# A change to a kernel

A Trainium2 kernel in raw Bass. Each change is traced through the code before it is run; then its result is given, and at the end why.

## The inputs

From the reference program:

~~~python
D_MODEL = 1024
BATCH = 1
SEQ = 256
DEPTH = 2
CHUNK = 64
D_CONV = D_MODEL // 4
CONV_WIDTH = 31
SB_HEAD_DIM = 64
D_SB = D_MODEL // 2
N_SB_HEADS = D_SB // SB_HEAD_DIM
RET_HEAD_DIM = 64
D_RET = D_MODEL // 4
N_RET_HEADS = D_RET // RET_HEAD_DIM
D_MIX = D_CONV + D_SB + D_RET
D_IN_PROJ = 2 * D_CONV + 3 * D_SB + 4 * D_RET
D_FF = ((8 * D_MODEL // 3 + 127) // 128) * 128
Q_BLOCK = 128
ROPE_BASE = 10000.0
EPS = 1e-6
GRID_W = 64
CTX_LEN = 256
N_HEADS = 8
Q_LORA = 384
KV_LORA = 256
QK_NOPE = 64
QK_ROPE = 32
V_HEAD = 64
ATTN_SCALE = (QK_NOPE + QK_ROPE) ** -0.5
HY_WIDTH = 512
HY_EMB = 17
HY_FILTER_HIDDEN = 64
HY_DECAY_MIN = -math.log(1e-2) / 1.5
HY_DECAY_MAX = -math.log(1e-2) / 0.3
D_FF_2 = 2816
N_EXPERTS = 8
TOP_K = 2
N_DENSE = (DEPTH + 1) // 2
N_MOE = DEPTH // 2
KV_START = Q_LORA
HY_START = KV_START + KV_LORA + QK_ROPE
GATE_START = HY_START + 3 * HY_WIDTH
IN_COLS = GATE_START + 2 * D_MODEL
_drawn_inputs = setup_inputs
def setup_inputs(seed=0):
    out = dict(first_inputs(seed))
    for name, value in second_inputs(seed + 1).items():
        if name != "x":
            out[name + "_2"] = value
    return out
def setup_inputs(seed=0):
    import zlib
    import numpy as np
    out = dict(_drawn_inputs(seed))
    spreads = {}
    factors = {'ffn1_norm': 2.791,
     'conv_ln_g': 4.416,
     'conv_ln_b': 5.982,
     'ret_norm_g': 5.092,
     'ffn2_norm': 4.08,
     'ctx_2': 3.856,
     'norm1_g_2': 3.638,
     'norm2_g_2': 4.852,
     'q_norm_g_2': 8.0,
     'kv_norm_g_2': 8.0,
     'w_uk_2': 2.801,
     'hy_short_b_2': 4.221,
     'hy_b1_2': 8.0,
     'hy_b2_2': 5.566,
     'hy_freq_2': 8.0,
     'hy_decay_2': 4.145,
     'final_g_2': 2.843}
    for name, (base, spread) in spreads.items():
        noise = np.random.default_rng([zlib.crc32(name.encode()), seed]).standard_normal(out[name].shape)
        drawn = base * np.exp(spread * noise) if base else spread * noise
        out[name] = __import__('jax').numpy.asarray(drawn.astype(out[name].dtype))
    for name, factor in factors.items():
        out[name] = (out[name] * factor).astype(out[name].dtype)
    return out
~~~

## The kernel

This version passes the check below. Parts that the changes do not touch are left out, as marked.

~~~python
from contextlib import ExitStack
import math
import concourse.bass as bass
from concourse import mybir
import numpy as np
F32 = mybir.dt.float32
F32R = mybir.dt.float32r
ALU = mybir.AluOpType
ACT = mybir.ActivationFunctionType
AX = mybir.AxisListType
T = 256
D = 1024
# ... lines 13 to 24 left out
SPLIT = 6
# ... lines 26 to 69 left out
    def next(self, k):
        self.seen[k] += 1
        return self.base[k] + self.seen[k]
# ... lines 73 to 88 left out
def program(nc, A, out):
    with ExitStack() as ctx:
        def sb(name, shape, dt=F32):
            return ctx.enter_context(nc.sbuf_tensor(name, shape, dt))
        def sem(name):
            return ctx.enter_context(nc.semaphore(name))
# ... lines 95 to 98 left out
        S = nc.alloc_sbuf_tensor_at("scratch", [128, 2 * SPLIT * 1024], F32, offset=split_at)
# ... lines 100 to 136 left out
        rows = S[:, 0:640].rearrange("p (a b) -> p a b", b=128)
# ... lines 138 to 147 left out
        earlier = sb("earlier", [128, NE, NE])
        small = sb("small", [128, 64])
        epsc, onec, zeroc, halfc = (small[:, 40 + i:41 + i] for i in range(4))
        def m(a, n):
            return M[:, a * 256:(a + n) * 256].rearrange("p (n t) -> p n t", t=T)
        CA, CB = m(0, 2), m(2, 2)
        QK1 = m(4, 8)
        V1 = M[:, 12 * 256:16 * 256].rearrange("p (a n) -> p a n", a=2)
        QKR = m(16, 4)
        VR = M[:, 20 * 256:22 * 256].rearrange("p (a n) -> p a n", a=2)
        GR = m(22, 2)
        rcos = M[:, 24 * 256:25 * 256]
        rsin = M[:, 25 * 256:26 * 256]
        DR = M[:, 26 * 256:32 * 256].rearrange("p (h n) -> p h n", h=4)
        VP = M[:, 32 * 256:32 * 256 + 2 * 288].rearrange("p (i n) -> p i n", i=2)
        CY = m(36, 2)
        U = m(0, 12)
# ... lines 165 to 170 stand in the diff
                                  "dve_to_act", "dve_rows", "act_done", "dve_done", "dve_to_pool", "act_to_pool")}
        dve_rows = hs["dve_rows"]
        pe_to_act, pe_to_dve, act_to_pe, act_to_dve, dve_to_pe, dve_to_act, act_done, dve_done = (
            hs[n] for n in ("pe_to_act", "pe_to_dve", "act_to_pe", "act_to_dve", "dve_to_pe", "dve_to_act",
                            "act_done", "dve_done"))
        dve_to_pool, act_to_pool = hs["dve_to_pool"], hs["act_to_pool"]
        landed = [sem(f"landed{s}") for s in range(RAW)]
        weight_high = sem("weight_high")
        weight_split = sem("weight_split")
        weight_used = sem("weight_used")
        consts_in = sem("consts_in")
# ... lines 182 to 187 stand in the diff
            return (w[0:kt * 128, n0:n0 + n].rearrange("(k p) n -> p k n", p=128), kt, n)
        def ffn_units(wg, wu, u0, wd, riders=None):
            us = []
            for kind, f in (FFN if riders is None else FFN_MOD):
                if kind == "mod":
                    at = riders[1] + f // 4 * 512
                    us.append((riders[0][f % 4 * 256:(f % 4 + 1) * 256, at:at + 512].rearrange("(k p) n -> p k n", p=128),
                               2, 512))
                elif kind == "down":
                    us.append((wd[f * 128:(f + 1) * 128, :].rearrange("p (k n) -> p k n", k=KT), KT, 128))
                else:
                    us.append(cols(wg if kind == "gate" else wu, (u0 if kind == "up" else 0) + f * 128, 128))
            return us
        def item_units(wg, wu, wd):
            us = []
            for kind, g, j in ITEM:
                n = GROUPS[g]
# ... lines 205 to 217 left out
        def in2_units(l, full):
            w = A["w_in_2"][l]
            at = ([0, 128, 256] if full else []) + KV_UNITS + ([HY0 + 128 * i for i in range(12)] if full else [])
            return [cols(w, a, 128) for a in at]
        def qkv_units(l, full):
            us = [cols(A["w_uq_2"][l], h * 96, 96, 3) for h in range(8)] if full else []
            us += [cols(A["w_uk_2"][l], j * 128, 128, 2) for j in range(4)]
            return us + [cols(A["w_uv_2"][l], j * 128, 128, 2) for j in range(4)]
        def merge_units(l):
            us = []
            for n in range(KT):
                us += [cols(A["w_in_2"][l], GATE0 + n * 128, 128), cols(A["w_in_2"][l], GATE0 + D + n * 128, 128),
                       cols(A["w_br_attn_2"][l], n * 128, 128, 4), cols(A["w_br_hy_2"][l], n * 128, 128, 4)]
# ... lines 231 to 250 left out
        MIXES = (("c0", 0, True), ("x0", 0, True), ("c1", 1, False), ("x1", 1, True))
        places2, sizes2 = {}, {}
        at = Place(2 * one.u, [2 * y for y in one.land])
        for inst, l, full in MIXES:
            phases = [("ffx", FFU), ("ffc", FFU)] if inst == "c1" else []
            phases += [(inst + "in", 18 if full else 3), (inst + "qkv", 16 if full else 8)]
            phases += [(inst + "merge", 32), (inst + "out", KT)] if full else []
# ... lines 258 to 275 left out
        for l in range(2):
            at = 0
            for k in ("ffn1_norm", "mix_norm", "ffn2_norm", "conv_b", "conv_ln_g", "conv_ln_b", "ret_norm_g"):
                at = row(l, at, vec(A[k][l]))
            at = row(l, at, A["conv_w"][l].rearrange("w (a b) -> (w a) b", b=128))
            assert at == 94
            row(2, 48 * l, vec(A["b_mod_2"][l]))
        at = 0
        for k in ("norm1_g_2", "norm2_g_2", "q_norm_g_2", "kv_norm_g_2", "hy_short_b_2", "hy_bias_2"):
            for l in range(2):
                at = row(3, at, vec(A[k][l]))
        for k in (A["final_norm"], A["final_g_2"], A["c_2"][0], A["c_ctx_2"]):
# ... lines 288 to 290 left out
        for l in range(2):
            at = row(4, at, A["hy_short_w_2"][l].rearrange("w (a b) -> (w a) b", b=128))
# ... lines 293 to 296 left out
        def _(sp):
# ... lines 298 to 306 left out
            sp.dma_start(ident[:, :], A["k_ident"]).then_inc(vectors_in, 16)
            for i, name in enumerate(("x", "ctx_2")):
                sp.dma_start(S[:, TOKENS + i * 2048:TOKENS + (i + 1) * 2048].rearrange("p (a d) -> p a d", a=2),
                             A[name][0].rearrange("(a p) d -> p a d", p=128)).then_inc(vectors_in, 16)
            for dst, src in vectors[:HALF_V]:
                sp.dma_start(dst, src).then_inc(vectors_in, 16)
            with sp.Fori(0, 2) as l:
                p = places1(l)
                w1, w2 = lay(A["ffn1_w_in"], l), lay(A["ffn1_w_out"], l)
                wm = lay(A["w_mod_2"], l)
                stream(ffn_units(w1, w1, FF, w2, (wm, 0)), p["ffn1"], FF1)
                w1, w2 = lay(A["mix_w_in"], l), lay(A["mix_w_out"], l)
                stream([cols(w1, n * 128, 128) for n in range(IN1)], p["in"], FF1)
                stream([cols(w2, n * 128, 128) for n in range(KT)], p["out"], IN1)
                w1, w2 = lay(A["ffn2_w_in"], l), lay(A["ffn2_w_out"], l)
                stream(ffn_units(w1, w1, FF, w2, (wm, MODH * 128)), p["ffn2"], KT)
            before = FF1
            def phase(name, units):
                nonlocal before
# ... lines 326 to 328 left out
            for inst, l, full in MIXES:
                if inst == "c1":
                    for nm in ("ffx", "ffc"):
                        phase(nm, ffn_units(A["ffn_w_gate_2"][0], A["ffn_w_up_2"][0], 0, A["ffn_w_down_2"][0]))
                phase(inst + "in", in2_units(l, full))
                phase(inst + "qkv", qkv_units(l, full))
                if full:
                    phase(inst + "merge", merge_units(l))
                    phase(inst + "out", [cols(A["w_out_2"][l], n * 128, 128) for n in range(KT)])
            sp.wait_ge(weight_split, OFF + moe_at.u)
            sp.wait_ge(plan_ready, 1)
            with sp.Fori(0, sp.value_load(plan[0:1, 32:33], min_val=1, max_val=ITEMS)) as i:
                e = sp.value_load(plan[0:1, bass.ds(i + 16, 1)], min_val=0, max_val=NE - 1)
                wg, wu, wd = (lay(A[k].rearrange("o e k n -> (o e) k n"), e)
                              for k in ("moe_w_gate_2", "moe_w_up_2", "moe_w_down_2"))
                stream(item_units(wg, wu, wd), place_moe(i), FFU)
        NT = 10
        @block.gpsimd
        def _(pool):
            heard = Heard("pool", hs)
            def const(dst, src):
                pool.dma_start(dst, src).then_inc(consts_in, 16)
            for dst, name in CONSTS:
                const(dst, A[name])
            const(rt[:, :, :], A["moe_router_2"][0].rearrange("(k p) e -> p k e", p=128))
# ... lines 354 to 359 stand in the diff
                                      (12032, 2, A["k_negt"]),
                                      (10370, 1, A["hy_freq_2"][l].rearrange("(a b) -> a b", b=1)),
# ... lines 362 to 367 stand in the diff
            pool.wait_ge(stored, 32)
        def bank(h):
            return W[:, h, :] if h < 4 else ACC[:, 2 * (h - 4):2 * (h - 4) + 2, :].rearrange("p a t -> p (a t)")
        SZ, SE, SN, SW = (S[:, i * 3072:(i + 1) * 3072].rearrange("p (h n) -> p h n", h=8) for i in range(4))
        fc, fsn, fs0 = (S[:, i * 512:(i + 1) * 512].rearrange("p (a f) -> p a f", a=2) for i in range(3))
        fcn = S[:, 1536:1792].rearrange("p (a f) -> p a f", a=2)
        ginv = S[:, 1792:2816].rearrange("p (f t) -> p f t", f=4)
        KF = S[:, 2816:5376].rearrange("p (f n) -> p f n", f=5)
        HH = S[:, 5888:7936].rearrange("p (a s n) -> p a s n", a=2, s=2)
        DECAY = S[:, 7936:8960]
        HSUM = S[:, 7936:8960].rearrange("p (a n) -> p a n", a=2)
        w3 = S[0:64, 8960:9984]
        ENV = S[:, 9984:12032].rearrange("p (a s n) -> p a s n", a=2, s=2)
        w1s, w2s, zs = S[0:17, 9984:10048], S[0:64, 10048:10112], S[0:17, 10112:10368]
        fq, b1c, b2c = (S[0:64, c:c + 1] for c in (10370, 10371, 10372))
        negt = S[:, 12032:12034]
        u_s, k_s, s_s = (S[0:64, c:c + 256] for c in (5888, 6144, 6400))
        ZT = S[:, 9984:11008].rearrange("p (a n) -> p a n", a=2)
        YF = S[:, 7936:9984].rearrange("p (f n) -> p f n", f=4)
        TMP = S[:, 11008:12032].rearrange("p (a n) -> p a n", a=2)
        P2 = S[:, 2816:3840].rearrange("p (a n) -> p a n", a=2)
        PT2 = S[:, 3840:4864].rearrange("p (a n) -> p a n", a=2)
        ROT = S[:, 4864:5376].rearrange("p (a t) -> p a t", a=2)
# ... lines 391 to 402 left out
        def _(pe):
# ... lines 404 to 473 left out
            def stick_scores(q, k):
                for h in range(8):
                    b, qh, kh = bank(h), q(h), k(h)
# ... lines 477 to 484 left out
            def mix1(p):
# ... lines 486 to 494 left out
                for h in range(8):
                    b = bank(h)
# ... lines 497 to 501 left out
                values(8, V1, SW, bank)
                pe.wait_ge(act_to_pe, heard.next("act_to_pe"))
                for h in range(4):
                    q, k = QKR[side(h), h // 2, :], QKR[side(h), 2 + h // 2, :]
                    f32(bank(h)[:, 0:256], k[:, 0:128], q)
                    last = f32(bank(h)[:, 256:384], k[:, 128:256], q[:, 128:256])
                last.then_inc(pe_to_dve, 1)
                pe.wait_ge(dve_to_pe, heard.next("dve_to_pe"))
                values(4, VR, SE, lambda h: bank(4 + h))
# ... lines 511 to 524 left out
            def attention(KN):
                nk = KN // 128
                for i in range(16 + 2):
                    if i < 16:
                        h, j = i // 2, i % 2
                        f32(W[:, i % 2, 0:KN], TT[0:96, h, j * 128:(j + 1) * 128], KTt[:, h, 0:KN]
                            ).then_inc(pe_to_dve, 1)
                    if 1 <= i <= 16:
                        pe.wait_ge(dve_to_pe, heard.next("dve_to_pe"))
                        for a in range(nk):
                            last = nc.tensor.transpose(W[:, 2 + (i - 1) % 2, a * 128:(a + 1) * 128],
                                                       P2[:, (i - 1) % 2, a * 128:(a + 1) * 128], ident[:, :])
                        last.then_inc(pe_to_act, 1)
                    if i >= 2:
                        pe.wait_ge(act_to_pe, heard.next("act_to_pe"))
                        h = (i - 2) // 2
                        for a in range(nk):
                            last = f32(ACC[0:64, 2 * (i % 2), 0:128], V2[:, a, h * 64:(h + 1) * 64],
# ... lines 543 to 552 stand in the diff
                pe.wait_ge(act_to_pe, heard.next("act_to_pe"))
                for a in range(2):
                    for c in range(2):
                        last = f32(W[:, 2 * a + c, :], s_s[:, a * 128:(a + 1) * 128], w3[:, c * 512:(c + 1) * 512])
                last.then_inc(pe_to_dve, 1)
                pe.wait_ge(act_to_pe, heard.next("act_to_pe"))
                for c in range(4):
                    for n in range(4):
                        last = f32(W[:, 0, c:c + 1], ENV[:, n // 2, n % 2, c * 128:(c + 1) * 128], ones[:, 0:1],
                                   n == 0, n == 3)
                last.then_inc(pe_to_dve, 1)
                pe.wait_ge(dve_to_pe, heard.next("dve_to_pe"))
                for f in range(5):
                    table = (fc, fc, fs0, fs0, fcn)[f]
                    o = W[:, 1, :] if f == 4 else bank(4 + f)
# ... lines 568 to 573 stand in the diff
                                                   ident[:, :])
                last.then_inc(pe_to_act, 1)
                pe.wait_ge(act_to_pe, heard.next("act_to_pe"))
                for f in range(4):
                    for a in range(2):
                        last = f32(bank(4 + f), (fc, fsn)[f // 2][:, a, f % 2 * 128:f % 2 * 128 + 128], ZT[:, a, :],
                                   a == 0, a == 1)
                last.then_inc(pe_to_dve, 1)
                pe.wait_ge(dve_to_pe, heard.next("dve_to_pe"))
                for c in range(4):
                    for f in range(4):
                        last = f32(W[:, c, 0:T], YF[:, f, c * 128:(c + 1) * 128], ginv[:, f, :], f == 0, f == 3)
                last.then_inc(pe_to_dve, 1)
            def mix2(inst, full):
                x = inst[0] == "x"
                norm()
                linear(places2[inst + "in"], IN2(full), lambda n: (Hhi, Hlo), to_in2(full), by_tile=True)
                for i in range(2 if x else 1):
                    last = f32(W[0:96, 1 + i, 0:T], selk[:, i, :], PQ[:, 5, :])
                last.then_inc(pe_to_dve, 1)
                for kt in ([3] if full else []) + [2]:
                    norm(kt)
                for _ in range(5 if full else 2):
                    pe.wait_ge(dve_to_pe, heard.next("dve_to_pe"))
                linear(places2[inst + "qkv"], QKV(full),
                       lambda n: (Ghi, Glo) if full and n < 8 else (Ghi[:, 3:5, :], Glo[:, 3:5, :]),
                       lambda n: "act", token_major=tuple(range(12 if full else 4, 16 if full else 8)))
                if not full:
                    return
                if x:
                    for h in range(8):
                        last = f32(W[0:96, h // 2, h % 2 * T:h % 2 * T + T], perm96[:, :], TT[0:96, h, :])
# ... lines 606 to 612 stand in the diff
                pe.wait_ge(dve_to_pe, heard.next("dve_to_pe"))
                linear(places2[inst + "out"], [(KT, 128)] * KT, lambda n: (Hhi, Hlo), lambda n: "act")
            def gather(tok):
                for k in range(KT):
                    for a in range(2):
                        last = mm(GP[:, k, :], tok[:, a, k * 128:(k + 1) * 128], sel[:, a, :], start=a == 0, stop=a == 1,
                                  skip_group_check=True)
                last.then_inc(pe_to_act, 1)
            def scatter(r):
                for d in range(4):
                    for y in (Yhi, Ylo):
                        at = (4 * r + d) * 128
                        last = mm(ACC[:, 4 + d, :], y[:, at:at + 128], selT[:, :], start=y is Yhi, stop=y is Ylo,
                                  skip_group_check=True)
                last.then_inc(pe_to_dve, 1)
            def turn(g):
                pe.wait_ge(dve_to_pe, heard.next("dve_to_pe"))
# ... lines 630 to 685 left out
            for k in range(KT):
                for a in range(2):
                    src = TOKENS + a * D + k * 128
                    last = nc.tensor.transpose(ACC[:, k, a * 128:(a + 1) * 128], S[:, src:src + 128], ident[:, :])
# ... lines 690 to 694 left out
            for k in range(KT):
                for a in range(2):
                    src = TOKENS + 2048 + a * D + k * 128
                    last = nc.tensor.transpose(W[:, k // 2, k % 2 * T + a * 128:k % 2 * T + a * 128 + 128],
                                               S[:, src:src + 128], ident[:, :])
# ... lines 700 to 713 left out
            for inst, l, full in MIXES:
                if inst == "c1":
# ... lines 716 to 718 left out
                mix2(inst, full)
# ... lines 720 to 777 left out
        def _(act):
# ... lines 779 to 783 left out
            def tell(name):
                A_(small[0:1, 50:51], small[0:1, 51:52], ACT.Copy)
                act.drain().then_inc(hs[name], 1)
            def split_units(p, units):
                def one_unit(n, size):
# ... lines 789 to 791 left out
                    A_(whi[:, sl, 0:w], raw[:, s, 0:w], ACT.Copy).then_inc(weight_high, 1)
# ... lines 793 to 815 left out
            def hidden(p, order):
                N = len(order)
                at = AT[N]
                def one_unit(n, w):
# ... lines 820 to 822 left out
                    A_(whi[:, sl, 0:w], raw[:, s, 0:w], ACT.Copy).then_inc(weight_high, 1)
                def high(f):
# ... lines 825 to 827 left out
                    A_(hhi[:, f % 2, 0:T], hd[:, f % 3, 0:T], ACT.Copy).then_inc(act_to_dve, 1)
# ... lines 829 to 842 left out
            def mix1(p):
                def evac(n, b):
                    if n < 2:
                        return A_(CA[:, n, :], b[:, 0:T], ACT.Copy)
                    if n < 4:
                        return A_(CB[:, n - 2, :], b[:, 0:T], ACT.Sigmoid)
                    if n < 12:
                        return A_(QK1[:, n - 4, :], b[:, 0:T], ACT.Copy)
                    if n < 16:
                        return A_(V1[:, :, (n - 12) * 128:(n - 11) * 128], b[:, 0:T].rearrange("p (a n) -> p a n", a=2), ACT.Copy)
                    if n < 20:
                        return A_(QKR[:, n - 16, :], b[:, 0:T], ACT.Copy)
                    if n < 22:
                        return A_(VR[:, :, (n - 20) * 128:(n - 19) * 128], b[:, 0:T].rearrange("p (a n) -> p a n", a=2), ACT.Copy)
# ... lines 857 to 866 left out
                for h in range(8):
                    A_(SZ[:, h, :], bank(h)[:, 0:384], ACT.Copy, scale=0.125)
# ... lines 869 to 877 left out
                for h in range(8):
                    A_(TT[h % 2 * 64:h % 2 * 64 + 64, 2 + h // 2, :], bank(h)[0:64, 0:T], ACT.Copy)
                tell("act_to_pe")
                act.wait_ge(pe_to_act, heard.next("pe_to_act"))
                for h in range(4):
                    A_(TT[h % 2 * 64:h % 2 * 64 + 64, 6 + h // 2, :], bank(4 + h)[0:64, 0:T], ACT.Copy)
# ... lines 884 to 897 left out
                act.wait_ge(act_done, heard.next("act_done"))
                split_x(TT, 0, Hhi, 0, 8)
                out_and_square(p["out"], X)
            def out_and_square(p, res):
                def evac(n, b):
                    act.wait_ge(dve_to_act, heard.next("dve_to_act"))
                    return A_(TT[:, n, :], res[:, n, :], ACT.Square)
                linear(p, [(KT, 128)] * KT, lambda n: "act", evac)
            def split_x(src, a, dst, b, n):
                A_(dst[:, b:b + n, :], src[:, a:a + n, :], ACT.Copy).then_inc(act_to_dve, 1)
            def attention(KN):
                for i in range(17):
                    if i < 16:
                        act.wait_ge(dve_to_act, heard.next("dve_to_act"))
                        c = i % 2 * 4
                        A_(P2[:, i % 2, 0:KN], W[:, i % 2, 0:KN], ACT.Exp, bias=small[:, c:c + 1], scale=SCALE,
                           accum_out=small[:, c + 1:c + 2]).then_inc(act_to_dve, 1)
# ... lines 915 to 921 stand in the diff
                act.wait_ge(dve_to_act, heard.next("dve_to_act"))
                link(A_(DECAY, DECAY, ACT.Abs))
                for a in range(2):
                    A_(ENV[:, a, :, :].rearrange("p s n -> p (s n)"), DECAY, ACT.Exp, scale=negt[:, a:a + 1])
# ... lines 926 to 936 stand in the diff
                t0 = T if x else 0
                norm(X if x else C, shift=lambda k: MOD[:, l, k, st:st + 1], dst=Hhi)
                def evac_in(n, b):
                    return A_(PQ[:, n if full else n + 3, :], b[:, 0:T], ACT.Copy)
                linear(places2[inst + "in"], IN2(full), to_in2(full), evac_in)
                tell("act_done")
                act.wait_ge(act_done, heard.next("act_done"))
                if full:
                    norm(PQ, 3, dst=Ghi, after="self")
                norm(PQ[:, 3:5, :], 2, dst=Ghi, at=3, after="one" if full else "self")
                def evac_qkv(n, b):
                    if full and n < 8:
                        return A_(TT[0:96, n, :], b[0:96, 0:T], ACT.Copy)
                    n -= 8 if full else 0
                    if n < 4:
                        A_(KTt[0:64, 2 * n, t0:t0 + T], b[0:64, 0:T], ACT.Copy)
                        return A_(KTt[0:64, 2 * n + 1, t0:t0 + T], b[64:128, 0:T], ACT.Copy)
                    n -= 4
                    return A_(V2[:, t0 // 128:t0 // 128 + 2, n * 128:(n + 1) * 128],
                              b[:, 0:T].rearrange("p (a n) -> p a n", a=2), ACT.Copy)
                linear(places2[inst + "qkv"], QKV(full), lambda n: "act", evac_qkv)
# ... lines 958 to 964 stand in the diff
                def evac_merge(n, b):
                    j, w = n // 4, n % 4
                    return A_(PQ[:, (4, 2)[j % 2] + w, :], b[:, 0:T], ACT.Sigmoid)
                p = places2[inst + "merge"]
                upto = split_units(p, [a * b for a, b in MERGE])
                upto(LEAD)
                for n in range(len(MERGE)):
                    upto(n + 1 + LEAD)
                    if to_merge(n) == "act":
                        act.wait_ge(weight_used, OFF + p.u + n + 1)
                        evac_merge(n, W[:, n % 4, :]).then_inc(act_to_pe, 1)
                        if n % 4 == 1:
                            tell("act_to_dve")
                act.wait_ge(dve_to_act, heard.next("dve_to_act"))
                split_x(TT, 0, Hhi, 0, 8)
                out_and_square(places2[inst + "out"], X if x else C)
                if not x:
                    tell("act_done")
                    act.wait_ge(act_done, heard.next("act_done"))
            def split_rows():
                act.wait_ge(dve_to_act, heard.next("dve_to_act"))
                A_(Yhi[:, :], Y, ACT.Copy).then_inc(act_to_dve, 1)
            def item(p):
                at = {x: n for n, x in enumerate(ITEM)}
                def one_unit(n, w):
# ... lines 990 to 992 left out
                    A_(whi[:, sl, 0:w], raw[:, s, 0:w], ACT.Copy).then_inc(weight_high, 1)
                def high(g):
                    act.wait_ge(pe_to_act, heard.next("pe_to_act"))
                    A_(hgi[:, g % 2, 0:GROUPS[g]], W[:, 2 * (g % 2), 0:GROUPS[g]], ACT.Copy).then_inc(act_to_dve, 1)
# ... lines 997 to 999 left out
                for g in range(NG):
# ... lines 1001 to 1006 left out
                    if g == 3:
                        upto(n + SPLIT + 1)
                        act.wait_ge(pe_to_act, heard.next("pe_to_act"))
                        A_(now[:, 4:5], ACC[:, 6, 0:1], ACT.Copy)
                        A_(selT[:, :], ACC[:, 4, :], ACT.Copy)
# ... lines 1012 to 1015 left out
                A_(Hhi[:, :, 0:128], GP, ACT.Copy).then_inc(act_to_pe, 1)
# ... lines 1017 to 1019 left out
                A_(Hlo[:, :, 0:128], GP, ACT.Copy).then_inc(act_to_pe, 1)
# ... lines 1021 to 1023 left out
            for b in range(4):
                A_(X[:, 2 * b:2 * b + 2, :], ACC[:, 2 * b:2 * b + 2, :], ACT.Copy)
# ... lines 1026 to 1028 left out
            A_(CS4[:, :, 0:2], CS[:, :, :], ACT.Copy).then_inc(act_to_dve, 1)
            act.wait_ge(pe_to_act, heard.next("pe_to_act"))
            for b in range(4):
                A_(C[:, 2 * b:2 * b + 2, :], W[:, b, :].rearrange("p (k t) -> p k t", k=2), ACT.Copy)
# ... lines 1033 to 1046 left out
            for inst, l, full in MIXES:
                if inst == "c1":
# ... lines 1049 to 1052 left out
                mix2(inst, full, l)
# ... lines 1054 to 1056 left out
            for o, dst in ((W, TOKhi), (ACC, TOKlo)):
                act.wait_ge(pe_to_act, heard.next("pe_to_act"))
                for b in range(4):
                    A_(dst[:, b // 2, b % 2 * 512:b % 2 * 512 + 512],
                       W[:, b, :] if o is W else ACC[:, 2 * b:2 * b + 2, :].rearrange("p k t -> p (k t)"), ACT.Copy)
            tell("act_to_pe")
            for dst in (Hhi, Hlo):
                act.wait_ge(pe_to_act, heard.next("pe_to_act"))
                A_(dst[:, :, 0:128], GP, ACT.Copy).then_inc(act_to_pe, 1)
# ... lines 1066 to 1073 left out
            for a in range(2):
                act.wait_ge(pe_to_act, heard.next("pe_to_act"))
                for b in range(2):
                    A_(S[:, a * 1024 + b * 512:a * 1024 + b * 512 + 512], W[:, 2 * a + b, :], ACT.Copy)
                tell("act_to_pool")
        @block.vector
        def _(dve):
# ... lines 1081 to 1085 left out
            def tell(name):
                V.memset(small[0:1, 48:49], 0.0)
                dve.drain().then_inc(hs[name], 1)
            def settle():
                tell("dve_done")
                dve.wait_ge(dve_done, heard.next("dve_done"))
# ... lines 1092 to 1108 left out
            def norm(src, gain, kt=KT, shift=None, hi=None, lo=None, at=0, to=None, told=False):
# ... lines 1110 to 1124 left out
                if hi is None:
                    settle()
# ... lines 1127 to 1177 left out
            def mix1(p):
# ... lines 1179 to 1182 left out
                def conv(n):
# ... lines 1184 to 1186 left out
                    if n >= 4:
                        for j, i in taps[4 * (n - 4):4 * (n - 3)]:
# ... lines 1189 to 1193 left out
                            if i == 1:
                                settle()
# ... lines 1196 to 1206 left out
                for h in range(8):
                    V.tensor_tensor(SW[:, h, :], SZ[:, h, :], bank(h)[:, 0:384], ALU.subtract)
# ... lines 1209 to 1212 left out
                for h in range(4):
                    V.tensor_tensor(SE[:, h, :], bank(h)[:, 0:384], DR[:, h, :], ALU.mult)
# ... lines 1215 to 1225 left out
                settle()
# ... lines 1227 to 1240 left out
                        V.tensor_scalar(small[:, c:c + 1], small[:, c + 2:c + 3], -SCALE, None, ALU.mult
                                        ).then_inc(dve_to_act, 1)
                    if i >= 2:
                        dve.wait_ge(pe_to_dve, heard.next("pe_to_dve"))
                        h, j = (i - 2) // 2, i % 2
                        V.tensor_copy(OA[h % 2 * 64:h % 2 * 64 + 64, h // 2, j * 128:(j + 1) * 128],
                                      ACC[0:64, 2 * (i % 2), 0:128])
                    if i < 16:
                        dve.wait_ge(act_to_dve, heard.next("act_to_dve"))
                        link(V.reciprocal(small[:, c + 3:c + 4], small[:, c + 1:c + 2]))
                        V.tensor_scalar(P2[:, i % 2, 0:KN], P2[:, i % 2, 0:KN], small[:, c + 3:c + 4], None, ALU.mult
                                        ).then_inc(dve_to_pe, 1)
            tables = 0
            def sine_argument(b, o):
                link(V.tensor_scalar(u_s, o, b, fq, ALU.add, ALU.mult))
                link(V.tensor_scalar(k_s, u_s, 1.0 / (2 * math.pi), ROUND, ALU.mult, ALU.add))
                link(V.tensor_scalar(k_s, k_s, ROUND, None, ALU.subtract))
# ... lines 1258 to 1268 stand in the diff
                sine_argument(b2c, W[0:64, 1, 0:T])
                dve.wait_ge(pe_to_dve, heard.next("pe_to_dve"))
                tell("dve_to_act")
                dve.wait_ge(act_to_dve, heard.next("act_to_dve"))
                for a in range(2):
                    for s in range(2):
                        V.tensor_tensor(HH[:, a, s, :], W[:, 2 * a + s, :], ENV[:, a, s, :], ALU.mult)
                settle()
                link(V.memset(HH[0:1, 0, 1, :], 0.0))
                tell("dve_to_act")
                dve.wait_ge(pe_to_dve, heard.next("pe_to_dve"))
                V.reciprocal(rn, W[:, 0, 0:4])
# ... lines 1281 to 1286 stand in the diff
                    kr, ki, ka = KF[:, f, :], KF[:, 2 + f, :], KF[:, 4 if f == 0 else 1, :]
                    V.tensor_tensor(YF[:, f, :], zr, kr, ALU.mult)
                    V.tensor_tensor(TMP[:, 0, :], zi, ki, ALU.mult)
                    V.tensor_tensor(YF[:, 2 + f, :], zr, ki, ALU.mult)
                    V.tensor_tensor(TMP[:, 1, :], zi, ka, ALU.mult)
                    settle()
                    V.tensor_tensor(YF[:, f, :], YF[:, f, :], TMP[:, 0, :], ALU.subtract)
                    V.tensor_tensor(YF[:, 2 + f, :], YF[:, 2 + f, :], TMP[:, 1, :], ALU.add)
                    settle()
                tell("dve_to_pe")
                for c in range(4):
                    bias = PV[:, 3, 66 + 4 * l + c:67 + 4 * l + c]
                    V.tensor_scalar(U[:, c, :], U[:, c, :], bias, None, ALU.mult)
                settle()
                dve.wait_ge(pe_to_dve, heard.next("pe_to_dve"))
                for c in range(4):
                    V.scalar_tensor_tensor(U[:, 4 + c, :], W[:, c, 0:T], rn[:, c:c + 1], U[:, c, :], ALU.mult, ALU.add)
                settle()
                V.tensor_tensor(U[:, 4:8, :], U[:, 4:8, :], U[:, 8:12, :], ALU.mult)
                settle()
            def mix2(inst, full, l):
                x = inst[0] == "x"
# ... lines 1309 to 1320 left out
                linear(places2[inst + "in"], IN2(full), to_in2(full), evac_in)
                settle()
# ... lines 1323 to 1327 left out
                    link(V.tensor_tensor(ROT[64:96, 1, :], W[64:96, 2, 0:T], msin[64:96, :], ALU.mult))
                    link(V.tensor_tensor(ROT[64:96, 0, :], ROT[64:96, 0, :], ROT[64:96, 1, :], ALU.add))
                else:
                    link(V.tensor_copy(ROT[64:96, 0, :], W[64:96, 1, 0:T]))
                V.tensor_copy(KTt[64:96, :, t0:t0 + T], ROT[64:96, 0, :].unsqueeze(1).broadcast_to([32, 8, T]))
                if full:
                    norm(PQ, lambda k: PV[:, 3, 32 + 3 * l + k:33 + 3 * l + k], 3, hi=Ghi, lo=Glo, told=True)
                norm(PQ[:, 3:5, :], lambda k: PV[:, 3, 38 + 2 * l + k:39 + 2 * l + k], 2, hi=Ghi, lo=Glo, at=3, told=not full)
                linear(places2[inst + "qkv"], QKV(full), lambda n: "act", None)
                if not full:
                    return
                dve.wait_ge(weight_used, OFF + places2[inst + "qkv"].u + sizes2[inst + "qkv"])
                tell("dve_to_pool")
                if x:
                    dve.wait_ge(pe_to_dve, heard.next("pe_to_dve"))
                    for h in range(8):
                        rotate(TT[0:96, h, :], TT[0:96, h, :], W[0:96, h // 2, h % 2 * T:h % 2 * T + T], mcos[:, :],
# ... lines 1345 to 1351 stand in the diff
                def evac_merge(n, b):
                    j = n // 4
                    if n % 4 == 2:
                        dve.wait_ge(act_to_dve, heard.next("act_to_dve"))
                        V.tensor_tensor(TT[:, j, :], PQ[:, (4, 2)[j % 2], :], b[:, 0:T], ALU.mult
                                        ).then_inc(dve_to_pe, 1)
                    else:
                        V.tensor_tensor(PQ[:, j % 2, :], PQ[:, (4, 2)[j % 2] + 1, :], b[:, 0:T], ALU.mult
                                        ).then_inc(dve_to_pe, 1)
                        settle()
                        V.tensor_tensor(TT[:, j, :], TT[:, j, :], PQ[:, j % 2, :], ALU.add)
                linear(places2[inst + "merge"], MERGE, to_merge, evac_merge)
                tell("dve_to_act")
                split_lo(TT, 0, Hhi, Hlo, 0, 8).then_inc(dve_to_pe, 1)
                def evac_out(n, b):
                    V.scalar_tensor_tensor(res[:, n, :], b[:, 0:T], MOD[:, l, 16 + n, st:st + 1], res[:, n, :],
                                           ALU.mult, ALU.add).then_inc(dve_to_act, 1)
                linear(places2[inst + "out"], [(KT, 128)] * KT, lambda n: "dve", evac_out)
# ... lines 1370 to 1431 left out
            settle()
            dve.wait_ge(act_to_dve, heard.next("act_to_dve"))
            V.tensor_tensor(CS4[:, :, 2:4], CS[:, :, :], CS4[:, :, 0:2].bitcast(F32), ALU.subtract)
            settle()
            with dve.Fori(0, 2) as l:
# ... lines 1437 to 1448 left out
                settle()
# ... lines 1450 to 1455 left out
            settle()
            norm(X, lambda k: PV[:, 3, 74 + k:75 + k], to=X)
            for inst, l, full in MIXES:
                if inst == "c1":
                    for name, st, res in (("ffx", 0, X), ("ffc", 1, C)):
# ... lines 1461 to 1463 left out
                        settle()
                mix2(inst, full, l)
# ... lines 1466 to 1479 left out
            settle()
# ... lines 1481 to 1503 left out
            settle()
# ... lines 1505 to 1523 left out
            with dve.Fori(0, n_items) as i:
                heard.enter("items", i)
                item(place_moe(i), i)
                settle()
# ... lines 1528 to 1533 left out
            settle()
            norm(X, lambda k: PV[:, 3, 82 + k:83 + k])
            tell("dve_to_pe")
def tables():
# ... lines 1538 to 1586 left out
    got = dict(k_plan=plan, k_ident=ident, k_tri=tri, k_blk=blk, k_perm64=perm64, k_perm96=perm96, k_selk=selk, k_mask=mask,
               k_mcos=mcos, k_msin=msin, k_ret=ret, k_decay=decay.reshape(128, -1), k_dft=dft, k_hyz=hyz,
               k_negt=-tl.reshape(2, 128).T, k_earlier=earlier)
    return {k: np.ascontiguousarray(v, dtype=f) for k, v in got.items()}
def kernel(**inputs):
# ... lines 1592 to 1594 left out
    arrays, A = {}, {}
    for name, a in [*inputs.items(), *tables().items()]:
        a = np.ascontiguousarray(a)
        arrays[f"in_{name}"] = a
        A[name] = nc.dram_tensor(f"in_{name}", a.shape, mybir.dt.from_np(a.dtype), kind="ExternalInput").ap()
    out = nc.dram_tensor("out_0", (1, T, D), F32, kind="ExternalOutput").ap()
    nc.disable_value_cache = True
    program(nc, A, out)
    r = run_bass_kernel_spmd(nc, [arrays], core_ids=[0])
    return r.results[0]["out_0"]
~~~

## The check

Each version is built for the chip and then run in the instruction-level simulator with its race detector on. The run must end, and the outputs must be finite and agree with the reference within bounds. A version can fail by a data race, a semaphore race, a deadlock, NaN or inf, wrong values, a read of memory that it has not written, or a refusal by the build. The simulator fills memory that was never written with NaN and refuses most reads of bytes that still belong to an earlier tile.

## Change 1, to the kernel above

~~~diff
--- before.py
+++ after.py
@@ -165,6 +165,7 @@
         PQ = m(12, 6)
         KTt = M[0:96, 18 * 256:34 * 256].rearrange("p (h n) -> p h n", h=8)
         V2 = M[:, 34 * 256:42 * 256].rearrange("p (a n) -> p a n", a=4)
+        kept = nc.dram_tensor("kept", (128, 5 * 512), F32).ap()
         ACC = ctx.enter_context(nc.psum_tensor("ACC", [128, KT, T], F32))
         W = ctx.enter_context(nc.psum_tensor("W", [128, 4, 512], F32))
         hs = {n: sem(n) for n in ("pe_to_act", "pe_to_dve", "act_to_pe", "act_to_dve", "dve_to_pe",
@@ -182,6 +183,7 @@
         vectors_in = sem("vectors_in")
         table_in = sem("table_in")
         stored = sem("stored")
+        kept_out = sem("kept_out")
         plan_ready = sem("plan_ready")
         block = ctx.enter_context(nc.Block())
         def cols(w, n0, n, kt=KT):
@@ -354,6 +356,12 @@
             for inst, l, full in MIXES:
                 if full:
                     pool.wait_ge(dve_to_pool, heard.next("dve_to_pool"))
+                    if inst == "x0":
+                        pool.dma_start(S[:, 0:2816], A["k_dft"]).then_inc(table_in, 16)
+                        pool.wait_ge(dve_to_pool, heard.next("dve_to_pool"))
+                        pool.wait_ge(kept_out, 16)
+                        pool.dma_start(S[:, 2816:5376], kept).then_inc(table_in, 16)
+                        continue
                     for a, n, src in ((0, 2816, A["k_dft"]), (8960, 1024, A["hy_w3_2"][l]),
                                       (7936, 1024, A["hy_decay_2"][l].rearrange("a b -> (a b)").partition_broadcast(128)),
                                       (9984, 64, A["hy_w1_2"][l]), (10048, 64, A["hy_w2_2"][l]), (10112, 256, A["k_hyz"]),
@@ -362,6 +370,9 @@
                                       (10371, 1, A["hy_b1_2"][l].rearrange("(a b) -> a b", b=1)),
                                       (10372, 1, A["hy_b2_2"][l].rearrange("(a b) -> a b", b=1))):
                         pool.dma_start(S[0:src.shape[0], a:a + n], src).then_inc(table_in, 16)
+                    if inst == "c0":
+                        pool.wait_ge(act_to_pool, heard.next("act_to_pool"))
+                        pool.dma_start(kept, S[:, 2816:5376]).then_inc(kept_out, 16)
             for a in range(2):
                 pool.wait_ge(act_to_pool, heard.next("act_to_pool"))
                 pool.dma_start(out[0, a * 128:(a + 1) * 128, :], S[:, a * 1024:(a + 1) * 1024]).then_inc(stored, 16)
@@ -543,10 +554,7 @@
                                        PT2[:, i % 2, a * 128:(a + 1) * 128], a == 0, a == nk - 1)
                         last.then_inc(pe_to_dve, 1)
             tables = 0
-            def hyena():
-                nonlocal tables
-                tables += NT
-                pe.wait_ge(table_in, 16 * tables)
+            def hyena_filter():
                 f32(W[0:64, 0, 0:T], w1s, zs).then_inc(pe_to_dve, 1)
                 pe.wait_ge(act_to_pe, heard.next("act_to_pe"))
                 f32(W[0:64, 1, 0:T], w2s, s_s).then_inc(pe_to_dve, 1)
@@ -568,6 +576,15 @@
                     for a in range(2):
                         last = f32(o, table[:, a, f % 2 * 128:f % 2 * 128 + 128],
                                    HSUM[:, a, :] if f in (0, 1, 4) else HH[:, a, 0, :], a == 0, a == 1)
+            def hyena(again):
+                nonlocal tables
+                tables += 1 if again else NT
+                pe.wait_ge(table_in, 16 * tables)
+                if again:
+                    tables += 1
+                    pe.wait_ge(dve_to_pe, heard.next("dve_to_pe"))
+                else:
+                    hyena_filter()
                 for i in range(4):
                     for a in range(2):
                         last = nc.tensor.transpose(W[:, 2 + a, i * 128:(i + 1) * 128], U[:, i, a * 128:(a + 1) * 128],
@@ -606,7 +623,7 @@
                     last.then_inc(pe_to_dve, 1)
                     pe.wait_ge(dve_to_pe, heard.next("dve_to_pe"))
                 attention(512 if x else 256)
-                hyena()
+                hyena(inst == "x0")
                 pe.wait_ge(dve_to_pe, heard.next("dve_to_pe"))
                 linear(places2[inst + "merge"], MERGE,
                        lambda n: ((Hhi, Hlo), (Hhi, Hlo), (Ghi, Glo), (Ghi[:, 4:8, :], Glo[:, 4:8, :]))[n % 4], to_merge)
@@ -915,7 +932,7 @@
                     if i >= 1:
                         act.wait_ge(pe_to_act, heard.next("pe_to_act"))
                         A_(PT2[:, (i - 1) % 2, 0:KN], W[:, 2 + (i - 1) % 2, 0:KN], ACT.Copy).then_inc(act_to_pe, 1)
-            def hyena():
+            def hyena_filter():
                 for _ in range(2):
                     act.wait_ge(dve_to_act, heard.next("dve_to_act"))
                     A_(s_s, u_s, ACT.Sin).then_inc(act_to_pe, 1)
@@ -926,11 +943,18 @@
                 tell("act_to_dve")
                 act.wait_ge(dve_to_act, heard.next("dve_to_act"))
                 A_(ENV[:, :, :, :], HH[:, :, :, :], ACT.Abs).then_inc(act_to_pe, 1)
+            def hyena(inst):
+                if inst != "x0":
+                    hyena_filter()
                 act.wait_ge(pe_to_act, heard.next("pe_to_act"))
-                for f in range(5):
-                    A_(KF[:, f, :], W[:, 1, :] if f == 4 else bank(4 + f), ACT.Copy)
+                if inst != "x0":
+                    for f in range(5):
+                        A_(KF[:, f, :], W[:, 1, :] if f == 4 else bank(4 + f), ACT.Copy)
                 A_(ZT[:, :, :], W[:, 2:4, :], ACT.Copy)
                 tell("act_to_pe")
+                if inst == "c0":
+                    tell("act_to_pool")
+                    act.wait_ge(kept_out, 16)
             def mix2(inst, full, l):
                 x = inst[0] == "x"
                 st = 0 if x else 1
@@ -958,7 +982,7 @@
                 if not full:
                     return
                 attention(512 if x else 256)
-                hyena()
+                hyena(inst)
                 act.wait_ge(dve_to_act, heard.next("dve_to_act"))
                 split_x(PQ, 0, Ghi, 0, 4)
                 split_x(U, 4, Ghi, 4, 4)
@@ -1258,11 +1282,7 @@
                 link(V.scalar_tensor_tensor(u_s, k_s, -TWO_PI_HI, u_s, ALU.mult, ALU.add))
                 link(V.scalar_tensor_tensor(u_s, k_s, -TWO_PI_LO, u_s, ALU.mult, ALU.add))
                 V.tensor_scalar(u_s, u_s, PI_BELOW, -PI_BELOW, ALU.min, ALU.max).then_inc(dve_to_act, 1)
-            def hyena(l):
-                nonlocal tables
-                settle()
-                tables += NT
-                dve.wait_ge(table_in, 16 * tables)
+            def hyena_filter():
                 dve.wait_ge(pe_to_dve, heard.next("pe_to_dve"))
                 sine_argument(b1c, W[0:64, 0, 0:T])
                 dve.wait_ge(pe_to_dve, heard.next("pe_to_dve"))
@@ -1281,6 +1301,16 @@
                 V.tensor_tensor(HSUM[:, :, :], HH[:, :, 0, :], HH[:, :, 1, :], ALU.add)
                 settle()
                 V.tensor_tensor(HH[:, :, 0, :], HH[:, :, 0, :], HH[:, :, 1, :], ALU.subtract).then_inc(dve_to_pe, 1)
+            def hyena(l, again):
+                nonlocal tables
+                settle()
+                if again:
+                    tell("dve_to_pool")
+                    tell("dve_to_pe")
+                tables += 2 if again else NT
+                dve.wait_ge(table_in, 16 * tables)
+                if not again:
+                    hyena_filter()
                 dve.wait_ge(pe_to_dve, heard.next("pe_to_dve"))
                 for f in range(2):
                     zr, zi = bank(4 + f), bank(6 + f)
@@ -1345,7 +1375,7 @@
                                msin[:, :], (S[0:96, 2816 + 512 * h:3072 + 512 * h], S[0:96, 3072 + 512 * h:3328 + 512 * h]))
                     tell("dve_to_pe")
                 attention(512 if x else 256, PQ)
-                hyena(l)
+                hyena(l, inst == "x0")
                 tell("dve_to_act")
                 split_lo(PQ, 0, Ghi, Glo, 0, 4)
                 split_lo(U, 4, Ghi, Glo, 4, 4).then_inc(dve_to_pe, 1)
~~~

### Trace

1. Hunks in order.
   - A DRAM tensor `kept`, (128, 2560).
   - A semaphore `kept_out`.
   - Pool, x0: a `k_dft` DMA to `S[:, 0:2816]`, then a second `dve_to_pool` wait, a `kept_out` wait, and a DMA `kept` to `S[:, 2816:5376]`. Both DMAs increment `table_in`.
   - Pool, c0: an `act_to_pool` wait, then a DMA of `S[:, 2816:5376]` to `kept`.
   - PE: the filter part becomes `hyena_filter`; `hyena(again)` has new `table_in` counts and an extra `dve_to_pe` wait. The call passes `inst == "x0"`.
   - ACT: the same split. KF copies are skipped for x0; in c0 there are a `tell("act_to_pool")` and a `kept_out` wait.
   - DVE: the same split, with two extra tells for x0 and `tables += 2`.

2. Shapes and identity. KF is `S[:, 2816:5376]`, 2560 columns of fp32, and `kept` is 5 * 512 = 2560. Both sides are 128 partitions of fp32, so the DMA neither casts nor touches PSUM. The filter inputs are `hy_w3_2[l]`, `hy_decay_2[l]`, `hy_w1_2[l]` and so on. In `MIXES`, c0 and x0 both carry l = 0, so KF for x0 equals KF for c0. x1 has l = 1 and computes its own. c1 is not full and skips hyena everywhere. The reuse is right in value.

3. What else of the filter does x0 read? DVE reads `rn[:, c:c + 1]`, which `V.reciprocal(rn, W[:, 0, 0:4])` wrote in c0. `rn` must now survive the c0 merge and out, the x0 norms and the x0 attention, which writes `small` columns 0 to 7 (`c` is 0 or 4). The definition of `rn` is left out, so whether it survives is not decided by the printed lines. `fc`, `fsn` and `ginv` lie in S columns 0 to 2816 and come from the fresh `k_dft` load. `HH`, `HSUM` and `ENV` are not read outside the filter.

4. Handshake counts. `dve_to_pool`: c0 one tell, x0 two, x1 one; Pool waits for 1, 2, 3, 4. `act_to_pool`: c0 takes count 1, and the two output waits take 2 and 3 through `Heard`.
   In the filter PE makes four `pe_to_dve` increments and DVE four waits; DVE makes four `dve_to_act` increments (two sines, two tells) and ACT four waits; ACT makes three `act_to_pe` increments and PE three waits; `act_to_dve` is one and one. The subtract's `dve_to_pe` increment matches the PE wait before the KF matmuls. All of these leave together for x0. The extra `tell("dve_to_pe")` pairs with the new PE wait. Nothing deadlocks by count: Pool's new wait in c0 is on ACT, and ACT's new wait is on the store that follows.

5. Saving KF. In c0 ACT writes KF, and `tell` drains before its increment; by the Trainium skill's PSUM page a drain waits until the engine is idle. Pool then stores. Could merge weights overwrite KF during the store? ACT blocks at `act.wait_ge(kept_out, 16)` before `split_units` in the merge starts its copies to `whi`. The exact layout of the split slots over S is left out. The low halves are taken from the high halves, and `weight_high` gates them by its printed increment, though the DVE wait is left out. The store looks protected. Pool waits for `kept_out` at 16 before it reloads, so the DRAM write precedes the DRAM read.

6. Reloading KF over P2, PT2 and ROT. DVE's last attention trip, i = 17, waits on `pe_to_dve` from PE's last PT2 product, which follows every transpose of P2 on the in-order PE. ACT's PT2 writes precede those products. DVE then runs `settle()` and tells Pool. The reload cannot overrun attention. DVE reads KF after `table_in` reaches 16 * 12 = 192, which needs both loads in full.

7. PSUM in x0. PE's transposes write W banks 2 and 3. ACT's last PT2 copy out of them was awaited by `act_to_pe`. The new `dve_to_pe` wait puts DVE's last `OA` copy from ACC before PE's writes to `bank(4 + f)`, and orders U. ACT copies W 2 and 3 to ZT, and PE waits on `act_to_pe` before the products. No bank conflict appears.

8. `table_in` on PE. In c0 ten DMAs lead to 160, and both PE and DVE wait for 160, the sum of everything outstanding. In x0 PE does `tables += 1` and waits for 16 * 11 = 176, then only counts on to 12. x1 waits for 352 on both engines, again the full sum (22 DMAs). The odd value is 176. Which increments can bring 160 to 176? The `k_dft` load adds 16 and the `kept` load adds 16, on the same semaphore.

9. Is the `kept` load held until `k_dft` has landed? Pool issues `k_dft`, then waits on `dve_to_pool` (3) and `kept_out` (16, met since c0). DVE gives that third count by `tell("dve_to_pool")` before its own `dve.wait_ge(table_in, ...)`, so it does not imply that `k_dft` landed. Attention does not wait on `table_in` either. Nothing puts the completion of `k_dft` before the issue of `kept`.
   The two are on one Pool queue, but the Trainium skill's DMA page says two DMAs through one engine are not ordered in completion, and that when two DMAs in flight share a semaphore an intermediate threshold can be met by the later one's increments.

10. Does some other wait on PE cover it? After 176 PE waits on `dve_to_pe`, told before DVE's 192 wait, and then on `act_to_pe`, which depends on ACT's ZT copy alone. It then reads `(fc, fsn)` from S[:, 0:1536]. Nothing carries DVE's 192 to PE before these reads. Is the `kept` increment held back until after PE's wait? The reload depends on DVE's tell, which PE's `table_in` wait neither precedes nor gates. So 176 can be met by a mixture of the two loads, and PE could read `fc` while `k_dft` still writes it. In a usual schedule `k_dft` is issued before attention and lands long before, so values would come out right; the flaw is one of order.

11. Weighing. Values, counts, PSUM and the KF overlay hold as far as printed; `rn` rests on a left-out line. The fault met first is PE's `pe.wait_ge(table_in, 16 * tables)` at 176, which two unordered increments can satisfy. The unordered read of `fc` follows from the same wait. With a race detector on, a semaphore race is the likeliest report, unless it treats DMAs of one queue as completing in order.

Verdict before the run: it fails with a semaphore race (chance of passing: 30 in 100).

### Result

The version failed with a semaphore race.

~~~text
SemaphoreRace: Pool (I-4209) increments semaphore 127:table_in from 176 to 192 and is not ordered after PE (I-13050)'s wait for it >= 176, which can be met by Pool (I-4206) (incremented it to 176) and also by this update: on hardware the wait may pass after either.
~~~

## Trying a fix

Steps 8 to 10 found this: PE (I-13050) waits for `table_in` at 176, while Pool's I-4206 and I-4209 are the two x0 loads taking it to 176 and 192. PE has to wait for both, at 16 * 12.

~~~diff
--- before.py
+++ after.py
@@ -579,8 +579,7 @@
             def hyena(again):
                 nonlocal tables
-                tables += 1 if again else NT
+                tables += 2 if again else NT
                 pe.wait_ge(table_in, 16 * tables)
                 if again:
-                    tables += 1
                     pe.wait_ge(dve_to_pe, heard.next("dve_to_pe"))
                 else:
~~~

PE and DVE now both wait for 192, so both loads are counted. The x1 loads follow DVE's wait through `dve_to_pool`. No cycle arises: DVE tells Pool after attention, before it needs PE again, and `kept_out` stands at 16. The x1 total stays 352. What remains is whether `rn` survives from c0 to x0 and whether the left-out layout hides a race that the first report masked. Chance of passing: 80 in 100.

The patched version passed the check.

The run confirms that waiting for both loads, 192 on PE and DVE, removes the race; it was not run on a chip. The patch cures the fault but adds more order than needed. "PE has to wait for both" is too strong: in x0 PE never reads KF, so a semaphore of its own for the `kept` load would also do. Given up is the overlap of that load with PE's transposes and `ZT` products.

## Why change 1 failed

The rule is in the message and in the Trainium skill's DMA page: two DMAs in flight on one semaphore can fill each other's count, and one queue does not order their completions. In the kernel before the change PE and DVE waited for all of the phase's ten loads together, so no partial count was awaited.

On a chip the wait could pass with `k_dft` partly landed and PE could read stale `fc` or `fsn`; by the skill page the harm is possible, though DVE releases `k_dft` before attention, so the window is likely small; not run.

The trace in hindsight. The forecast before the first run was right. Steps 8 and 9 decided it, and step 10 shows that no other wait on PE covers it. Step 10 has one slip: `fc` and `fsn` are S[:, 0:1024], and columns 1024 to 1536 are `fs0`, which x0 does not read; its conclusion stands. Step 3 (`rn`) and step 5 (the split slots, the DVE wait) rested on left-out lines. The patched version keeps the KF save and reload and the unrefreshed `rn`, so its pass settles both doubts for the simulator.

To carry over. When a block of loads awaited as one total is split so that one engine waits for only the first of two DMAs on a semaphore, check that the second's increments are ordered after that wait, or after the first DMA's full increment; if they are ordered after neither, wait for the full total or give the second its own semaphore.
